# A change to a kernel

A Trainium2 kernel in Tile for eight cores. Each change is traced through the code before it is run; then its result is given, and at the end why.

## The inputs

From the reference program:

~~~python
D_MODEL = 1024
BATCH = 1
SEQ = 1024
DEPTH = 1
CHUNK = 64
SGU_CHUNK = 128
SGU_WIDTH = D_MODEL // 2
SGU_GROUPS = 4
SGU_GROUP_DIM = SGU_WIDTH // SGU_GROUPS
MLSTM_WIDTH = D_MODEL // 2
MLSTM_HEADS = 4
MLSTM_V_DIM = MLSTM_WIDTH // MLSTM_HEADS
MLSTM_QK_DIM = MLSTM_V_DIM // 2
QK_TOTAL = MLSTM_HEADS * MLSTM_QK_DIM
CONV_WIDTH = 4
MIX_WIDTH = SGU_WIDTH + MLSTM_WIDTH
IN_WIDTH = 2 * SGU_WIDTH + 2 * QK_TOTAL + 2 * MLSTM_WIDTH + 2 * MLSTM_HEADS
D_FF = ((8 * D_MODEL // 3 + 127) // 128) * 128
EPS = 1e-6
kernel_name = "hybrid_sgu_mlstm_macaron_block"
_drawn_inputs = setup_float32
def setup_float32(seed: int = 0) -> dict:
    key = jax.random.key(0)
    ks = jax.random.split(key, 24)
    def nrm(k, shape, scale):
        return jax.random.normal(k, shape, jnp.float32) * scale
    return {
        "x": nrm(ks[0], (BATCH, SEQ, D_MODEL), 1.0),
        "ffn1_norm": 1.0 + nrm(ks[1], (DEPTH, D_MODEL), 0.02),
        "ffn1_w_gate": nrm(ks[2], (DEPTH, D_MODEL, D_FF), D_MODEL ** -0.5),
        "ffn1_w_up": nrm(ks[3], (DEPTH, D_MODEL, D_FF), D_MODEL ** -0.5),
        "ffn1_w_down": nrm(ks[4], (DEPTH, D_FF, D_MODEL), D_FF ** -0.5),
        "mix_norm": 1.0 + nrm(ks[5], (DEPTH, D_MODEL), 0.02),
        "w_in": nrm(ks[6], (DEPTH, D_MODEL, IN_WIDTH), D_MODEL ** -0.5),
        "sgu_ln_g": 1.0 + nrm(ks[7], (DEPTH, SGU_WIDTH), 0.02),
        "sgu_ln_b": nrm(ks[8], (DEPTH, SGU_WIDTH), 0.02),
        "sgu_w": nrm(ks[9], (DEPTH, SGU_GROUPS, SGU_CHUNK, SGU_CHUNK), SGU_CHUNK ** -0.5),
        "sgu_b": 1.0 + nrm(ks[10], (DEPTH, SGU_GROUPS, SGU_CHUNK), 0.1),
        "conv_w": nrm(ks[11], (DEPTH, CONV_WIDTH, 2 * QK_TOTAL), CONV_WIDTH ** -0.5),
        "conv_b": nrm(ks[12], (DEPTH, 2 * QK_TOTAL), 0.02),
        "igate_b": nrm(ks[13], (DEPTH, MLSTM_HEADS), 0.1),
        "fgate_b": jnp.linspace(3.0, 6.0, MLSTM_HEADS, dtype=jnp.float32)[None, :]
                    + nrm(ks[14], (DEPTH, MLSTM_HEADS), 0.1),
        "mh_norm": 1.0 + nrm(ks[15], (DEPTH, MLSTM_WIDTH), 0.02),
        "w_out": nrm(ks[16], (DEPTH, MIX_WIDTH, D_MODEL), MIX_WIDTH ** -0.5),
        "ffn2_norm": 1.0 + nrm(ks[17], (DEPTH, D_MODEL), 0.02),
        "ffn2_w_gate": nrm(ks[18], (DEPTH, D_MODEL, D_FF), D_MODEL ** -0.5),
        "ffn2_w_up": nrm(ks[19], (DEPTH, D_MODEL, D_FF), D_MODEL ** -0.5),
        "ffn2_w_down": nrm(ks[20], (DEPTH, D_FF, D_MODEL), D_FF ** -0.5),
        "final_norm": 1.0 + nrm(ks[21], (D_MODEL,), 0.02),
    }
def setup_float32(seed=0):
    import zlib
    import numpy as np
    out = dict(_drawn_inputs(seed))
    spreads = {}
    factors = {'ffn1_norm': 5.295,
     'mix_norm': 3.153,
     'sgu_ln_g': 89.904,
     'sgu_ln_b': 94.918,
     'conv_b': 37.14,
     'igate_b': 200.0,
     'mh_norm': 200.0,
     'ffn2_norm': 36.043,
     'final_norm': 20.845,
     'sgu_b': 14.236}
    for name, (base, spread) in spreads.items():
        noise = np.random.default_rng([zlib.crc32(name.encode()), seed]).standard_normal(out[name].shape)
        drawn = base * np.exp(spread * noise) if base else spread * noise
        out[name] = __import__('jax').numpy.asarray(drawn.astype(out[name].dtype))
    for name, factor in factors.items():
        out[name] = (out[name] * factor).astype(out[name].dtype)
    return out
def setup_inputs():
    return {k: jnp.asarray(v).astype(jnp.bfloat16) for k, v in setup_float32(0).items()}
~~~

## The kernel

This version passes the check below. Parts that the changes do not touch are left out, as marked.

~~~python
import numpy as np
import ml_dtypes
from concourse import mybir, bass
from concourse.libnrt import (
    get_dma_mask_from_physical,
    PhysicalAddress,
    logical_to_physical_core_id,
)
BF = mybir.dt.bfloat16
F32 = mybir.dt.float32
ALU = mybir.AluOpType
ACTF = mybir.ActivationFunctionType
AX = mybir.AxisListType
POOL = mybir.EngineType.Pool
EPS = 1e-6
NT = 11
PIECES = ((0, 512), (512, 768), (768, 896), (896, 1024))
PIECES_M = ((0, 256), (256, 512), (512, 768), (768, 1024))
def input_shard_spec():
    s = {}
    for f in ("ffn1", "ffn2"):
        s[f + "_w_gate"] = (None, None, "hbm")
        s[f + "_w_up"] = (None, None, "hbm")
        s[f + "_w_down"] = (None, "hbm", None)
    s["x"] = (None, ("core_a", "core_b", "hbm"), None)
    return s
def _peer(arm, r):
    lg = arm.logical - arm.logical % 8 + r
    ph = logical_to_physical_core_id(lg, arm.node_id_4)
    pa = PhysicalAddress.from_phys(ph, node_id=arm.node_id_4)
    return pa, get_dma_mask_from_physical(arm.pa.phys, ph)
def kernel(tc, ins, outs):
    nc = tc.nc
    out = outs[0]
    def after(inst, other, why):
        tc.add_manual_dep(
            inst.ins,
            other.ins.name,
            mybir.DependencyInfo(
                mybir.DependencyClass.Sync, mybir.DependencyReason.DATA
            ),
            reason=why,
        )
# ... lines 44 to 72 left out
    ) as psum:
        def T(shape, dt, name, tag=None, bufs=1):
            if tag:
                return pool.tile(shape, dt, name=name, tag=tag, bufs=bufs)
            return pool.tile(shape, dt, name=name)
        cnt = [0]
        def PS(dt=F32):
            cnt[0] += 1
            n = "p%d" % cnt[0]
            if dt == F32:
                return psum.tile([128, 512], F32, name=n, tag="ps")
            return psum.tile([128, 1024], BF, name=n, tag="ps")
        xo = T([128, 1024], BF, "xo")
        xT = T([128, 2, 8, 128], BF, "xT")
        cb = T([128, 384], BF, "cb")
        ident, negm, ones = cb[:, 0:128], cb[:, 128:256], cb[:, 256:384]
        idf = T([4, 4], F32, "idf")
        tab = T([128, 32], F32, "tab")
        e4 = T([4, 132], F32, "e4")
        nsel = T([4, 768], BF, "nsel")
        half = T([128, 8], F32, "half")
        wg_ = T([128, 8, 1408], BF, "wg_")
        wu_ = T([128, 8, 1408], BF, "wu_")
        wd_ = T([128, NT, 1024], BF, "wd_")
        win = T([128, 8, 2568], BF, "win")
        wif = T([128, 8, 36], BF, "wif")
        hff = T([128, NT, 256], BF, "hff")
        recvP = T([128, 1024], BF, "recvP")
        halo = T([128, 8, 12], BF, "halo")
        stg = T([128, 8, 8], F32, "stg")
        cst = T([128, 8, 258], BF, "cst")
        allx = T([128, 7, 1026], BF, "allx")
        wz = hff[:, 0:2, :].rearrange("p a t -> p (a t)")
        nc.vector.memset(wz, 0.0)
        nc.vector.memset(half[:], -0.5)
        nc.sync.dma_start(out=xo[:], in_=ins["x"][0])
        wdma = []
        pace = [2]
        def wload(o, i, gate=None):
            d = nc.sync.dma_start(out=o, in_=i)
            if len(wdma) >= pace[0]:
                after(d, wdma[-pace[0]], "pace")
            if gate is not None:
                after(d, gate, "gate")
            wdma.append(d)
            return d
        def bc(dst, src):
            nc.sync.dma_start(out=dst, in_=src.partition_broadcast(128))
        def gload(name, src):
            g = T([128, 1024], BF, name, "gbt", 2)
            bc(g[:], src)
            return g
        def strided(dst, src):
            nc.sync.dma_start(
                out=dst, in_=src.rearrange("(c p) -> p c", p=128),
                allow_slow_non_contiguous=True,
            )
        nc.scalar.preload_act_table(ACTF.Sqrt)
# ... lines 131 to 134 left out
        cw = T([128, 4, 5], BF, "cw")
        lng = T([128, 512], BF, "lng")
        lnb = T([128, 512], BF, "lnb", "tE")
        bsb = T([128, 512], BF, "bsb", "tyb")
        mhn = T([128, 512], BF, "mhn", "tmhn")
        igb = T([36, 2], BF, "igb")
        pids = []
        def get_pid():
            pids.append(nc.sync.partition_id())
        small = [
            lambda: nc.sync.dma_start(out=sgw[:], in_=ins["sgu_w"][0].rearrange("g t s -> t g s")),
            lambda: nc.sync.dma_start(
                out=tab[:], in_=tab_d[bass.ds(pids[0], 1), :, :].rearrange("o p c -> (o p) c")),
            lambda: strided(cw[:, :, 0], ins["conv_w"][0, 0]),
            lambda: strided(cw[:, :, 1], ins["conv_w"][0, 1]),
            lambda: strided(cw[:, :, 2], ins["conv_w"][0, 2]),
            lambda: strided(cw[:, :, 3], ins["conv_w"][0, 3]),
            lambda: strided(cw[:, :, 4], ins["conv_b"][0]),
            lambda: bc(lng[:], ins["sgu_ln_g"][0]),
            lambda: bc(lnb[:], ins["sgu_ln_b"][0]),
            lambda: bc(bsb[:], ins["sgu_b"][0].rearrange("g t -> (g t)")),
            lambda: bc(mhn[:], ins["mh_norm"][0]),
            lambda: nc.sync.dma_start(out=idf[:], in_=idf_d[:, :]),
            lambda: nc.sync.dma_start(out=e4[:], in_=e4_d[:, :]),
            lambda: nc.sync.dma_start(out=nsel[:], in_=nsel_d[:, :]),
            lambda: nc.sync.dma_start(out=igb[0:4, 0:1], in_=ins["igate_b"][0].rearrange("(h o) -> h o", o=1)),
            lambda: nc.sync.dma_start(out=igb[32:36, 1:2], in_=ins["fgate_b"][0].rearrange("(h o) -> h o", o=1)),
        ]
        def ffn_w(f, ch, gates=None, order=0):
            gates = gates or {}
            G, U, Dn = (ins[f + s][0] for s in ("_w_gate", "_w_up", "_w_down"))
            j0, gu = 0, []
            for ci, w in enumerate((2, 2, 2, 2, 3)):
                c = slice(j0 * 128, (j0 + w) * 128)
                j0 += w
                if ci not in ch:
                    continue
                gu.append((wg_, G, c, ci))
                gu.append((wu_, U, c, ci))
            if order:
                gu.sort(key=lambda t: t[0] is wu_)
            for dst, src, c, ci in gu:
                wload(
                    dst[:, :, c], src[:, c].rearrange("(k p) c -> p k c", p=128), gates.get(ci)
                )
            k0 = 0
            for ci, w in enumerate((4, 4, 3)):
                if ci + 5 in ch:
                    wload(
                        wd_[:, k0 : k0 + w, :],
                        Dn[k0 * 128 : (k0 + w) * 128, :].rearrange(
                            "(k p) c -> p k c", p=128
                        ),
                        gates.get(5 + ci),
                    )
                k0 += w
        WI = ins["w_in"][0]
        def win_load(c0, c1, gate=None):
            return wload(
                win[:, :, c0:c1], WI[:, c0:c1].rearrange("(k p) c -> p k c", p=128), gate
            )
        def wo(k, n):
            return (wg_ if n == 0 else wu_)[:, k, 640:1152]
        def wo_load(k0, n, gate=None):
            wload(
                (wg_ if n == 0 else wu_)[:, k0 : k0 + 4, 640:1152],
                ins["w_out"][0, k0 * 128 : (k0 + 4) * 128, n * 512 : n * 512 + 512].rearrange(
                    "(k p) c -> p k c", p=128
                ),
                gate,
            )
        sqj = T([128, 1024], BF, "sqj")
        def norm_begin(name, xg=None):
            return [
                T([128, 5], F32, name + "ss"),
                T([128, 1024], BF, name + "xg", "xg") if xg is None else xg,
                name,
            ]
        def norm_sq(st, xin, i, pieces):
            ss, n = st[0], len(pieces)
            c = slice(*pieces[i])
            nc.scalar.activation(
                sqj[:, c], xin[:, c], ACTF.Square, scale=1.0 / 32, accum_out=ss[:, i : i + 1]
            )
            if i == 1:
                nc.gpsimd.tensor_scalar(
                    ss[:, 4:5], ss[:, 0:1], ss[:, 1:2], EPS, ALU.add, ALU.add
                )
            elif 1 < i < n - 1:
                nc.gpsimd.tensor_tensor(ss[:, 4:5], ss[:, 4:5], ss[:, i : i + 1], ALU.add)
        def norm_xg(st, xin, g, c0, c1):
            nc.vector.tensor_tensor(st[1][:, c0:c1], xin[:, c0:c1], g[:, c0:c1], ALU.mult)
        def norm_rstd(st, last, r=None):
            ss, xg, name = st
            if r is None:
                r = T([128, 1], F32, name + "r")[:]
            v = T([128, 1], F32, name + "u")
            nc.scalar.activation(v[:], ss[:, last : last + 1], ACTF.Sqrt, bias=ss[:, 4:5])
            st.append(r)
            return lambda: nc.vector.reciprocal(r, v[:])
        def warm(n):
            p = PS()
            for _ in range(n):
                nc.tensor.matmul(p[:], wz[:, 0:128], wz, start=True, stop=True)
        def diag_rstd(st):
            dr = T([128, 128], BF, st[2] + "dr", "dr")
            nc.vector.tensor_scalar(dr[:], ident, st[3], None, ALU.mult)
            return dr
        def norm_T(st, dst, x, gT, pgT):
            dr = diag_rstd(st)
            for k0, k1 in ((4, 8), (0, 4)):
                ph = PS()
                for k in range(k0, k1):
                    c = slice((k - k0) * 128, (k - k0) * 128 + 128)
                    nc.tensor.matmul(
                        ph[:, c], x[:, k * 128 : k * 128 + 128], dr[:], start=True, stop=True
                    )
                if k0 == 4:
                    nc.vector.tensor_copy(gT[:], pgT)
                    for k in range(k0, k1):
                        c = slice((k - k0) * 128, (k - k0) * 128 + 128)
                        t = nc.scalar.mul(dst[:, k, :], ph[:, c], gT[:, k : k + 1])
                else:
                    nc.vector.tensor_tensor(
# ... lines 259 to 263 left out
            return t
        def raw_T(st, dst, c0, c1, eng):
            k0, k1 = c0 // 128, c1 // 128
            pt = PS(BF)
            for k in range(k0, k1):
                c = slice((k - k0) * 128, (k - k0) * 128 + 128)
                nc.tensor.transpose(pt[:, c], st[1][:, k * 128 : k * 128 + 128], ident)
            src = pt[:, 0 : c1 - c0].rearrange("p (k t) -> p k t", k=k1 - k0)
            cp = nc.scalar.copy if eng == "act" else nc.vector.tensor_copy
            if eng == "later":
                return lambda: cp(dst[:, k0:k1, :], src)
            cp(dst[:, k0:k1, :], src)
        def scaled_T(st, dst, last=None):
# ... lines 277 to 280 left out
            for k in range(8):
                nc.tensor.matmul(
                    ph[k // 4][:, (k % 4) * 128 : (k % 4) * 128 + 128],
                    st[1][:, k * 128 : k * 128 + 128], dr[:], start=True, stop=True,
                )
            for q, cp in enumerate((nc.scalar.copy, nc.vector.tensor_copy)):
                t = cp(dst[:, q * 4 : q * 4 + 4, :], ph[q][:].rearrange("p (k t) -> p k t", k=4))
            return dr, t
        def ffn_mm(p, j, t0, t1, which=2, ks=range(8)):
            c = slice(j * 128, j * 128 + 128)
            for w, oo in ((wg_, 0), (wu_, 256)) if which == 2 else (((wg_, 0), (wu_, 256))[which],):
                for k in ks:
                    nc.tensor.matmul(
                        p[:, oo + t0 * 128 : oo + t1 * 128].rearrange(
                            "p (b t) -> p b t", b=t1 - t0
                        ),
                        w[:, k, c],
                        xT[:, t0:t1, k, :],
                        start=(k == ks[0]),
                        stop=(k == ks[-1]),
                    )
        def ffn_act(name, p, j):
            sg = pool.tile([128, 256], F32, name=name + "sg%d" % j, tag="sg", bufs=2)
            nc.scalar.activation(sg[:], p[:, 0:256], ACTF.Silu)
            nc.vector.tensor_tensor(hff[:, j, :], sg[:], p[:, 256:512], ALU.mult)
        def ffn_up(name, NS):
            ps = [PS() for _ in range(NS)]
            for which in range(2):
                for j in range(NS):
                    ffn_mm(ps[j], j, 0, 1, which, (4, 5, 6, 7, 0, 1, 2, 3))
            for j in range(NS):
                ffn_mm(ps[j], j, 1, 2)
                ffn_act(name, ps[j], j)
            for j in range(NS, NT):
                p = PS()
                ffn_mm(p, j, 0, 2)
                ffn_act(name, p, j)
                if j == NT - 2:
                    make_diag()
        def ffn_down(b, c0, c1):
            p = PS()
            for k in range(NT):
                nc.tensor.matmul(
                    p[:, 0 : c1 - c0],
                    hff[:, k, b * 128 : b * 128 + 128],
                    wd_[:, k, c0:c1],
                    start=(k == 0),
                    stop=(k == NT - 1),
                )
            return p
        shared = [recvP[:], halo[:], stg[:], cst[:], allx[:], xT[:, 1, :, :]]
        with tc.manual_schedule(engines={mybir.EngineType.PE, mybir.EngineType.Activation, mybir.EngineType.DVE, mybir.EngineType.SP, POOL}), tc.collective(replica_groups=[list(range(8))], shared_outs=shared, sems=18) as cc:
            s = cc.sems
            def pair_send(dst, src, sem, local=None):
                for arm in tc.SwitchCoreId([POOL], n=128):
                    cc.remote_dma(
                        dst, src, remote_sem=sem, pid=arm.pa.pnc ^ 1,
                        routing_id=arm.pa.rid, dma_engine_mask=0xFFFF, local_sem=local,
                    )
                    if local is not None:
                        cc.wait_inc(local, 16, acquire_for_writing=[src])
                return cc.wait_inc(sem, 16, acquire=[dst])
            def ffn(name, resid, sems, dst, nst, g, xr, up, mid=None, mid2=None, post=None, raw=None):
                up()
                nc.scalar.preload_act_table(ACTF.Sqrt)
                sp = T([128, 1024], BF, name + "sp", "sp")
                for n in range(2):
                    c = slice(n * 512, n * 512 + 512)
                    p = ffn_down(1, n * 512, n * 512 + 512)
                    cp = nc.scalar.copy(sp[:, c], p[:])
                    w = pair_send(recvP[:, c], sp[:, c], sems[n])
                if mid:
                    mid(cp)
                for n in range(2):
                    c = slice(n * 512, n * 512 + 512)
                    nc.vector.scalar_tensor_tensor(
                        xr[:, c], recvP[:, c], 0.5, resid[:, c], ALU.mult, ALU.add
                    )
                for i, (c0, c1) in enumerate(PIECES):
                    c = slice(c0, c1)
                    p = ffn_down(0, c0, c1)
                    nc.vector.scalar_tensor_tensor(
                        dst[:, c], p[:, 0 : c1 - c0], 0.5, xr[:, c], ALU.mult, ALU.add
                    )
                    norm_sq(nst, dst, i, PIECES)
                    norm_xg(nst, dst, g, c0, c1)
                    if raw is not None and i > 0:
                        raw_T(nst, raw, *PIECES[i - 1], "act" if i == 1 else "dve")
                    if mid2 and i == 0:
                        mid2()
                    if post:
                        post(i)
            warm(5)
            pgt = PS(BF)
            nc.tensor.transpose(pgt[:, 0:8], g8[:], ident[0:8, 0:8])
            warm(2)
            sta = norm_begin("n1a", xo)
            nc.vector.tensor_tensor_reduce(
                sqj[:, 0:512], xo[:, 0:512], xo[:, 0:512], 1.0 / 1024, EPS,
                ALU.mult, ALU.add, sta[0][:, 4:5],
            )
            nc.scalar.activation(
                sqj[:, 512:1024], xo[:, 512:1024], ACTF.Square, scale=1.0 / 32,
                accum_out=sta[0][:, 1:2],
            )
            r1 = norm_rstd(sta, 1)
            gT = T([128, 8], F32, "gT")
            r1()
            t_x = norm_T(sta, xT[:, 0, :, :], xo, gT, pgt[:, 0:8])
            pair_send(xT[:, 1, :, :], xT[:, 0, :, :], s[0], s[17])
            nc.gpsimd.memset(wif[:], 0.0)
            nc.gpsimd.memset(allx[:], 0.0)
            diag = T([128, 4, 5, 128], BF, "diag")
            def make_diag():
                for c in range(4):
                    nc.vector.tensor_tensor(
                        diag[:, c, :, :],
                        ident.unsqueeze(1).to_broadcast([128, 5, 128]),
                        cw[:, c, :].unsqueeze(2).to_broadcast([128, 5, 128]),
                        ALU.mult,
                    )
            ffn_w("ffn1", (0,))
            c1 = slice(256, 512)
            for k0, gate in ((0, None), (4, t_x)):
                wload(
                    wg_[:, k0 : k0 + 4, c1],
                    ins["ffn1_w_gate"][0][k0 * 128 : k0 * 128 + 512, c1].rearrange(
                        "(k p) c -> p k c", p=128
                    ),
                    gate,
                )
            wload(wu_[:, :, c1], ins["ffn1_w_up"][0][:, c1].rearrange("(k p) c -> p k c", p=128))
            pace[0] = 3
            ffn_w("ffn1", range(2, 6))
            get_pid()
            for f in small[2:7]:
                f()
            ffn_w("ffn1", range(6, 8))
            del small[2:7]
            win_load(512, 768)
            gm = gload("gm", ins["mix_norm"][0])
            for f in small:
                f()
            win_load(768, 1024)
            g2 = gload("g2", ins["ffn2_norm"][0])
            gb = T([36, 2], F32, "gb")
            mhh = T([128, 512], BF, "mhh")
            v1 = T([128, 4, 129], BF, "v1")
            hred = T([128, 4, 3], F32, "hred")
            negm4 = T([128, 512], BF, "negm4")
            wT = T([128, 4, 128], BF, "wT")
            Q = T([128, 512], BF, "Q")
            rsf = T([128, 4, 8], F32, "rsf")
            def mixer_consts(cp):
                win_load(2560, 2568, cp)
                for c0 in (1280, 1024, 1536, 1792, 0):
                    win_load(c0, c0 + 256)
                nc.vector.tensor_scalar(mhh[:], mhn[:], 0.5, None, ALU.mult)
                pw = PS(BF)
                for g in range(4):
                    nc.tensor.transpose(pw[:, g * 128 : g * 128 + 128], sgw[:, g, :], ident)
                nc.scalar.copy(wT[:], pw[:, 0:512].rearrange("p (g t) -> p g t", g=4))
                nc.gpsimd.memset(wT[64:128, :, 0:64], 0.0)
                nc.gpsimd.tensor_copy(gb[0:4, 0:1], igb[0:4, 0:1])
                nc.gpsimd.tensor_scalar(gb[32:36, 1:2], igb[32:36, 1:2], -1.0, None, ALU.mult)
                nc.gpsimd.memset(v1[:, :, 128:129], 1.0)
                nc.gpsimd.tensor_copy(
                    negm4[:].rearrange("p (h t) -> p h t", h=4),
                    negm.unsqueeze(1).to_broadcast([128, 4, 128]),
                )
                nc.gpsimd.tensor_copy(
                    wif[:].rearrange("p k (a c) -> p k a c", a=9)[:, :, 0:9:8, :],
                    win[:, :, 2560:2568].rearrange("p k (a c) -> p k a c", a=2),
                )
                nc.gpsimd.tensor_copy(rsf[:], tab[:, 24:32].unsqueeze(1).to_broadcast([128, 4, 8]))
            hr = T([128, 8, 128], BF, "hr", "hr")
            x1 = T([128, 1024], F32, "x1", "x1")
            st2 = norm_begin("n2")
            xr1 = T([128, 1024], F32, "xr1", "xr")
            def sgu_consts2():
                pq = PS()
                nc.tensor.matmul(pq[:], ident, bsb[:], start=True, stop=False)
                for g in range(4):
                    nc.tensor.matmul(
                        pq[:, g * 128 : g * 128 + 128], lnb[:, g * 128 : g * 128 + 128],
                        wT[:, g, :], start=False, stop=(g == 3),
                    )
                nc.scalar.copy(Q[:], pq[:])
            ffn("f1", xo, s[1:3], x1, st2, gm, xr1, lambda: ffn_up("f1", 2), mixer_consts, sgu_consts2, None, hr)
            r2 = norm_rstd(st2, 3)
            nc.scalar.preload_act_table(ACTF.Softplus)
            pv = PS()
            def pv_mm(k0, k1):
                for k in range(k0, k1):
                    nc.tensor.matmul(
                        pv[:], hr[:, k, :], win[:, k, 512:1024], start=(k == 0), stop=(k == 7)
                    )
            pv_mm(0, 6)
            ev = raw_T(st2, hr, 896, 1024, "later")
            r2()
            hT = T([128, 8, 128], BF, "hT")
            scaled_T(st2, hT, ev)
            pv_mm(6, 8)
            pg = PS()
            pr = PS()
            pst = PS()
            for k in range(8):
                nc.tensor.matmul(
                    pg[0:36, 0:128],
# ... lines 490 to 493 left out
            def qk_mm(c):
                for k in range(8):
                    nc.tensor.matmul(
                        pr[:, c * 128 : c * 128 + 128],
                        win[:, k, 1024 + c * 128 : 1152 + c * 128],
                        hT[:, k, :], start=(k == 0), stop=(k == 7),
                    )
# ... lines 501 to 507 left out
            nc.scalar.preload_act_table(ACTF.Gelu_apprx_tanh)
            gv = T([128, 512], F32, "gv", "gv")
            nc.scalar.activation(gv[:], pv[:], ACTF.Gelu_apprx_tanh, scale=st2[3])
            rows = T([4, 3, 128], F32, "rows")
            nc.vector.tensor_tensor_scan(rows[:, 1, :], e4[:, 4:132], fl[:], 0.0, ALU.mult, ALU.subtract)
            nc.vector.scalar_tensor_tensor(
                rows[:, 0, :], pg[0:4, 0:128], gb[0:4, 0:1], rows[:, 1, :], ALU.add, ALU.subtract
            )
            Mb = T([4, 128], BF, "Mb")
# ... lines 517 to 521 left out
            nc.tensor.matmul(
                pst[:, 0:8], e4[:, 4:132], st[:].rearrange("p j h -> p (j h)"),
                start=True, stop=True,
            )
            for j in range(3):
                nc.tensor.transpose(pst[:, 8 + 4 * j : 12 + 4 * j], rows[:, j, :], idf[:])
            sv = T([128, 20], F32, "sv")
            nc.vector.tensor_copy(sv[:], pst[:, 0:20])
            acol, bcol, mcol = sv[:, 8:12], sv[:, 12:16], sv[:, 16:20]
            inc = cc.remote_dma_broadcast_einops(
                stg[:], sv[:, 0:8], remote_sem=s[4], repeat="R p c -> S p R c",
            )
            cc.wait_inc(s[4], inc, acquire=[stg[:]])
            wgt = T([128, 4], F32, "wgt")
            nc.vector.tensor_tensor(wgt[:], acol, sv[:, 0:4], ALU.subtract)
            hs = T([128, 4, 3], BF, "hs")
            t_hs = nc.scalar.copy(hs[:], prv[:, :, 125:128])
            inc = cc.remote_dma_broadcast_einops(
                halo[:], hs[:].rearrange("p k t -> p (k t)"),
                remote_sem=s[3], repeat="R p c -> S p R c",
            )
            cc.wait_inc(s[3], inc, acquire=[halo[:]])
            pace[0] = 2
            win_load(256, 512, t_hs)
            win_load(2048, 2304)
            win_load(2304, 2560)
            bst = T([128, 6], F32, "bst")
            nc.vector.bn_stats(bst[:], gv[:])
            nc.vector.tensor_copy(qkr[:, 0:2, 4:132], prv[:, 0:2, :])
            nc.scalar.copy(qkr[:, 2:4, 4:132], prv[:, 2:4, :])
            nc.scalar.preload_act_table(ACTF.Exp)
            wge = T([128, 4], F32, "wge")
            nc.scalar.activation(wge[:], wgt[:], ACTF.Exp)
            pvm = PS()
            def v_mm(k0, k1):
                for k in range(k0, k1):
                    nc.tensor.matmul(
                        pvm[:], hT[:, k, :], win[:, k, 1536:2048], start=(k == 0), stop=(k == 7)
                    )
            v_mm(0, 8)
            lt, ng = tab[:, 8:16], tab[:, 16:24]
            def bh(a):
                return a.unsqueeze(1).to_broadcast([128, 4, 8])
            stv = stg[:].rearrange("p r (j h) -> p j h r", j=2)
            blm = T([128, 4, 8], F32, "blm")
            t3 = T([128, 4, 8], F32, "t3")
            pin = T([128, 4, 8], F32, "pin")
            hsel = T([128, 12, 8], F32, "hsel")
            nc.vector.tensor_tensor(
                hsel[:], halo[:].rearrange("p r c -> p c r"),
# ... lines 572 to 574 left out
            nc.vector.tensor_reduce(
                hred[:], hsel[:].rearrange("p (k t) r -> p k t r", k=4), AX.X, ALU.add
            )
            nc.vector.tensor_tensor(t3[:], stv[:, 0], bh(ng), ALU.add)
            nc.vector.tensor_copy(qkr[:, :, 1:4], hred[:])
            nc.vector.tensor_tensor_scan(
                pin[:].rearrange("p h r -> p (h r)"), rsf[:].rearrange("p h r -> p (h r)"),
                blm[:].rearrange("p h r -> p (h r)"), 0.0, ALU.mult, ALU.add,
            )
            nc.vector.tensor_tensor(t3[:], t3[:], blm[:], ALU.add)
            nc.vector.tensor_tensor(t3[:], t3[:], pin[:], ALU.subtract)
            mz = T([128, 4], F32, "mz")
            nc.vector.tensor_reduce(mz[:], t3[:], AX.X, ALU.max)
            nc.vector.tensor_scalar(mz[:], mz[:], 0.0, None, ALU.max)
            mp = T([128, 4], F32, "mp")
            nc.vector.tensor_tensor(mp[:], pin[:, :, 7], mz[:], ALU.add)
            q2 = T([128, 4, 128], BF, "q2")
            pcs_ = {}
            def conv(hf):
                pc = PS()
                for c in range(2):
                    ch = hf * 2 + c
                    nc.tensor.matmul(
                        pc[:, c * 128 : c * 128 + 128], diag[:, ch, 4, :], ones,
                        start=True, stop=False,
                    )
                    for j in (3, 2, 1, 0):
                        nc.tensor.matmul(
                            pc[:, c * 128 : c * 128 + 128], diag[:, ch, j, :],
                            qkr[:, ch, 1 + j : 129 + j], start=False, stop=(j == 0),
                        )
                pcs_[hf] = pc
            ths = {}
            def conv_tanh(hf):
                th = ths[hf] = T([128, 256], F32, "th%d" % hf)
                nc.scalar.activation(th[:], pcs_[hf][:, 0:256], ACTF.Tanh, scale=0.5)
            def conv_act(hf):
                pc, th = pcs_[hf], ths[hf]
                nc.vector.scalar_tensor_tensor(
                    q2[:, hf * 2 : hf * 2 + 2, :].rearrange("p c t -> p (c t)"),
                    th[:], 1.0, pc[:, 0:256], ALU.add, ALU.mult,
                )
            conv(1)
# ... lines 618 to 620 left out
            def u_mm(c, k0=0, k1=8):
                for k in range(k0, k1):
                    nc.tensor.matmul(
                        pu[:, c * 128 : c * 128 + 128], win[:, k, c * 128 : c * 128 + 128],
                        hT[:, k, :], start=(k == 0), stop=(k == 7),
                    )
# ... lines 627 to 638 left out
            for hh in range(2):
# ... lines 640 to 642 left out
                nc.vector.tensor_tensor(
                    t3r[ph], t3v, mzv.unsqueeze(2).to_broadcast([64, 2, 8]), ALU.subtract
                )
            nc.scalar.activation(alr[:], t3r[:], ACTF.Exp)
            conv_act(1)
            nc.vector.tensor_copy(mpb[:], mp[:])
            nc.vector.tensor_tensor(mpd[:], mpb[0:4, :], e4[:, 0:4], ALU.mult)
            nc.vector.tensor_reduce(mpc[:], mpd[:], AX.X, ALU.add)
            for r in (0, 1):
                nc.gpsimd.tensor_scalar(dg[:, 1, r, :], ident, alr[:, 1, r : r + 1], None, ALU.mult)
            nc.scalar.copy(v1[:, :, 0:128], pvm[:].rearrange("p (h v) -> p h v", h=4))
            conv_tanh(0)
            k2 = q2[:, 2:4, :]
            u_mm(0)
            for c in range(2):
                nc.tensor.transpose(pkt[:, c * 128 : c * 128 + 128], k2[:, c, :], ident)
            u_mm(1)
            u_mm(2, 0, 2)
# ... lines 661 to 667 left out
            C = T([128, 2, 129], BF, "C")
            pcs = [PS(), PS()]
            for p_ in range(2):
                nc.tensor.matmul(
                    pcs[p_][:, 0:258], kw[:, 2 * p_ : 2 * p_ + 2, :].rearrange("p h d -> p (h d)"),
                    v1[:, 2 * p_ : 2 * p_ + 2, :].rearrange("p h v -> p (h v)"),
                    start=True, stop=True,
                )
            nc.vector.tensor_copy(C[0:64, 0, :], pcs[0][0:64, 0:129])
            nc.scalar.copy(C[0:64, 1, :], pcs[1][0:64, 0:129])
            nc.vector.tensor_copy(C[64:128, 0, :], pcs[0][64:128, 129:258])
            t_c = nc.scalar.copy(C[64:128, 1, :], pcs[1][64:128, 129:258])
            inc = cc.remote_dma_broadcast_einops(
                cst[:], C[:].rearrange("p a v -> p (a v)"), remote_sem=s[5],
# ... lines 682 to 687 left out
            ffn_w("ffn2", (0, 1), order=1)
            pe_ = PS()
            nc.tensor.matmul(pe_[:], ident, negm4[:], start=True, stop=False)
            for h in range(4):
                c = slice(h * 128, h * 128 + 128)
                nc.tensor.matmul(pe_[:, c], nsel[:, c], Mt[:], start=False, stop=(h == 3))
            ps2 = PS()
            for p_ in range(2):
                c = slice(p_ * 128, p_ * 128 + 128)
                nc.tensor.matmul(
                    ps2[:, c], nsel[:, 512 + p_ * 128 : 640 + p_ * 128], Mt[:], start=True, stop=True
                )
            pss = [PS(), PS()]
            for hh in range(2):
                lo = 64 * hh
                for p_ in range(2):
                    nc.tensor.matmul(
                        pss[hh][:, p_ * 128 : p_ * 128 + 128], k2[lo : lo + 64, p_, :],
                        q2[lo : lo + 64, p_, :], start=True, stop=True,
                    )
            mv = T([128, 2], F32, "mv")
            nc.vector.bn_aggr(mv[:], bst[:])
            nc.vector.tensor_tensor(mt[:], mcol, mpb[:], ALU.max)
            lv = T([128, 1], F32, "lv")
            nc.vector.tensor_scalar(lv[:], mv[:, 1:2], EPS, None, ALU.add)
            lr = T([128, 1], F32, "lr")
            nc.gpsimd.tensor_tensor(lr[:], lv[:], half[:, 0:1], ALU.pow)
            vn = T([128, 512], BF, "vn", "tmhn")
            nc.vector.scalar_tensor_tensor(
                vn[:], gv[:], mv[:, 0:1], lng[:], ALU.subtract, ALU.mult
            )
            for hh in range(2):
                ph = slice(64 * hh, 64 * hh + 64)
                nc.vector.tensor_copy(mpr[ph], mp[ph].rearrange("p (a b) -> p a b", b=2)[:, :, hh])
            nc.vector.scalar_tensor_tensor(fle[:], bcol, -1.0, mt[:], ALU.mult, ALU.subtract)
            nc.vector.tensor_scalar(vn[:], vn[:], lr[:, 0:1], None, ALU.mult)
            for r in range(7):
                nc.vector.tensor_scalar(dg[:, 0, r, :], ident, alr[:, 0, r : r + 1], None, ALU.mult)
            for r in (2, 5, 6):
                nc.gpsimd.tensor_scalar(dg[:, 1, r, :], ident, alr[:, 1, r : r + 1], None, ALU.mult)
            for r in (3, 4):
                nc.scalar.mul(dg[:, 1, r, :], ident, alr[:, 1, r : r + 1])
            pP = PS()
            po_ = [None, PS()]
            def po_mm(n, k0, k1):
                c = slice(2048 + n * 256, 2304 + n * 256)
                for k in range(k0, k1):
                    nc.tensor.matmul(
                        po_[n][:, 0:256], hT[:, k, :], win[:, k, c], start=(k == 0), stop=(k == 7)
                    )
            u_mm(2, 2, 8)
            u_mm(3)
            nc.tensor.matmul(pP[:], ident, Q[:], start=True, stop=False)
            for g in range(4):
                c = slice(g * 128, g * 128 + 128)
                nc.tensor.matmul(pP[:, c], vn[:, c], wT[:, g, :], start=False, stop=(g == 3))
            E = T([128, 512], BF, "E", "tE")
            for h in range(4):
                c = slice(h * 128, h * 128 + 128)
                nc.scalar.activation(E[:, c], pe_[:, c], ACTF.Exp, bias=acol[:, h : h + 1])
            S2 = T([128, 256], BF, "S2")
            for p_ in range(2):
                c = slice(p_ * 128, p_ * 128 + 128)
                nc.scalar.activation(S2[:, c], ps2[:, c], ACTF.Exp, bias=mpr[:, p_ : p_ + 1])
            nc.scalar.activation(fl_[:], fle[:], ACTF.Exp)
            W = T([128, 512], BF, "W", "tW")
            E_ = E[:].rearrange("p (a b t) -> p a b t", a=2, b=2)
            W_ = W[:].rearrange("p (a b t) -> p a b t", a=2, b=2)
            for hh in range(2):
                nc.vector.scalar_tensor_tensor(
                    W_[:, :, hh, :], pss[hh][:, 0:256].rearrange("p (a t) -> p a t", a=2),
                    1.0 / 32, E_[:, :, hh, :], ALU.mult, ALU.mult,
                )
# ... lines 761 to 781 left out
            nc.vector.tensor_tensor(
                yT[:, 0:4, :].rearrange("p g t -> p (g t)"), pP[:], uT[:], ALU.mult
            )
            def pnh(h):
                return pn[h % 2][:, (h // 2) * 129 : (h // 2) * 129 + 129]
            for hh in range(2):
                lo = 64 * hh
                for p_ in range(2):
                    h = 2 * p_ + hh
                    nc.tensor.matmul(
                        pnh(h), W[:, h * 128 : h * 128 + 128], v1[:, h, :], start=True, stop=False
                    )
                    nc.tensor.matmul(
                        pnh(h), q2s[lo : lo + 64, p_, :], Cs[lo : lo + 64, p_, :],
                        start=False, stop=True,
                    )
            po_mm(0, 4, 8)
# ... lines 799 to 802 left out
            rs_ = T([128, 2, 2], F32, "rs_")
            nm = T([128, 512], F32, "nm", "gv")
            flv = fl_[:].rearrange("p (a b) -> p b a", b=2)
            def heads(a, hh):
                return a[:].rearrange("p (a b v) -> p a b v", a=2, b=2)[:, :, hh, :]
# ... lines 808 to 818 left out
            for hh in range(2):
# ... lines 820 to 827 left out
                nc.vector.scalar_tensor_tensor(
                    D2[:, hh, :], dnn[:, hh, :], EPS, dnn[:, hh, :], ALU.mult, ALU.mult
                )
                nc.vector.scalar_tensor_tensor(
                    D2[:, hh, :], ssn[:, hh, :], 1.0 / 128, D2[:, hh, :], ALU.mult, ALU.add
                )
                nc.gpsimd.tensor_tensor(rs_[:, hh, :], D2[:, hh, :], half[:, 0:2], ALU.pow)
            yb = T([128, 512], BF, "yb", "tyb")
            for hh in range(2):
# ... lines 837 to 840 left out
                nc.vector.scalar_tensor_tensor(
                    heads(yb, hh), heads(to, hh), 1.0, heads(nm, hh), ALU.add, ALU.mult
                )
            pw_o = [PS() for _ in PIECES_M]
            def wo_mm(i, k0, k1):
                c0, c1 = PIECES_M[i]
                n = c0 // 512
                for k in (4, 6, 5, 7)[k0 - 4 : k1 - 4] if k0 >= 4 else range(k0, k1):
                    nc.tensor.matmul(
                        pw_o[i][:, 0 : c1 - c0], yT[:, k, :],
                        wo(k, n)[:, c0 - n * 512 : c1 - n * 512],
                        start=(k == 0), stop=(k == 7),
                    )
            for i in range(3):
                wo_mm(i, 0, 4)
            pyt = [PS(BF), PS(BF)]
            def yb_T(hh):
                for p_ in range(2):
                    h = 2 * p_ + hh
                    nc.tensor.transpose(
                        pyt[hh][:, p_ * 128 : p_ * 128 + 128], yb[:, h * 128 : h * 128 + 128], ident
                    )
            yTv = yT[:, 4:8, :].rearrange("p (a b) t -> p b a t", b=2)
            yb_T(0)
            wo_mm(3, 0, 4)
            yb_T(1)
            for hh, cp in enumerate((nc.scalar.copy, nc.scalar.copy)):
                cp(yTv[:, hh], pyt[hh][:, 0:256].rearrange("p (a t) -> p a t", a=2))
            nc.scalar.preload_act_table(ACTF.Sqrt)
            x2 = T([128, 1024], F32, "x2", "xr")
            st3 = norm_begin("n3")
            hr2 = T([128, 8, 128], BF, "hr2", "hr")
            for i, (c0, c1) in enumerate(PIECES_M):
                if i == 0:
                    wo_mm(0, 4, 6)
                    wo_mm(1, 4, 6)
                wo_mm(i, 6 if i < 2 else 4, 8)
                c = slice(c0, c1)
                nc.vector.tensor_tensor(x2[:, c], pw_o[i][:, 0 : c1 - c0], x1[:, c], ALU.add)
                if i == 1:
                    nc.gpsimd.tensor_tensor(st3[1][:, c], x2[:, c], g2[:, c], ALU.mult)
                elif i < 3:
                    norm_xg(st3, x2, g2, c0, c1)
                if i == 2:
                    raw_T(st3, hr2, *PIECES_M[0], "act")
                if i > 0:
                    norm_sq(st3, x2, i - 1, PIECES_M)
            norm_sq(st3, x2, 3, PIECES_M)
            NS = 4
            ps_n = [PS() for _ in range(NS)]
            def raw_mm(w, o, k0, k1, j0=0, j1=NS):
                for j in range(j0, j1):
                    for k in range(k0, k1):
                        nc.tensor.matmul(
                            ps_n[j][:, o : o + 128], w[:, k, j * 128 : j * 128 + 128],
                            hr2[:, k, :], start=(k == 0), stop=(k == 7),
                        )
# ... lines 898 to 911 left out
            pb = PS()
            nc.tensor.matmul(pb[:, 0:128], ones, dr3[0][:], start=True, stop=True)
            rb = T([128, 128], F32, "rb")
            nc.vector.tensor_copy(rb[:], pb[:, 0:128])
            raw_mm(wu_, 256, 0, 8)
            def up2():
                for j in range(NS):
                    p = ps_n[j]
                    gs = pool.tile([128, 2, 128], F32, name="gs%d" % j, tag="gs", bufs=2)
# ... lines 921 to 926 left out
                for j in range(NS):
                    p = ps_n[j]
                    ffn_mm(p, j, 1, 2)
                    sg = pool.tile([128, 256], F32, name="f2sgp%d" % j, tag="sg", bufs=2)
                    nc.scalar.activation(sg[:, 0:128], p[:, 128:256], ACTF.Silu)
                    nc.vector.tensor_tensor(hff[:, j, 128:256], sg[:, 0:128], p[:, 384:512], ALU.mult)
                for j in range(NS, NT):
                    p = PS()
                    ffn_mm(p, j, 0, 2)
                    ffn_act("f2", p, j)
            ffn_w("ffn2", range(2, 8), {2: dr3[1]})
            gf = gload("gf", ins["final_norm"][:])
            x3f = T([128, 1024], F32, "x3f", "x1")
            U16 = mybir.dt.uint16
            y = T([128, 1026], BF, "y")
            stf = norm_begin("nf", y)
            def tail(i):
                c0, c1 = PIECES[i]
                end = i == len(PIECES) - 1
                if end:
                    norm_rstd(stf, i, y[:, 1024:1026].bitcast(F32))()
                    c1 += 2
                for arm in tc.SwitchCoreId([POOL], n=512):
                    me = arm.logical % 8
                    if me > 0:
                        pa, mask = _peer(arm, 0)
                        cc.remote_dma(
                            allx[:, me - 1, c0:c1].bitcast(U16), y[:, c0:c1].bitcast(U16),
                            remote_sem=s[8 + me], pid=pa.pnc, routing_id=pa.rid,
                            dma_engine_mask=mask, local_sem=s[16],
                        )
                        if end:
                            cc.wait_inc(
                                s[16], len(PIECES) * bin(mask).count("1"),
                                acquire_for_writing=[y[:]], block_collective=True,
                            )
                    elif end:
                        for m in range(1, 8):
# ... lines 965 to 967 left out
                            )
            ffn("f2", x2, s[7:9], x3f, stf, gf, x2, up2, None, None, tail)
            def blk(b):
                t = y if b == 0 else allx[:, b - 1, :]
                r = t[:, 1024:1026].bitcast(F32)
                nc.vector.tensor_scalar(t[:, 0:1024], t[:, 0:1024], r, None, ALU.mult)
                nc.sync.dma_start(
                    out=out[0, b * 128 : b * 128 + 128, :], in_=t[:, 0:1024],
                    cond=(pids[0] == 0), cond_hint=True,
                )
            for b in (0, 1, 4, 5, 2, 6, 3, 7):
                blk(b)
~~~

## The check

Each version is built for the chip and then run in the instruction-level simulator with its race detector on. The run must end, and the outputs must be finite and agree with the reference within bounds. A version can fail by a data race, a semaphore race, a deadlock, NaN or inf, wrong values, a read of memory that it has not written, or a refusal by the build. The simulator fills memory that was never written with NaN and refuses most reads of bytes that still belong to an earlier tile. Tile gives a tile its slot at its first write; tiles of one tag take their slots in the order in which the code first writes them, while other ready work may be reordered; a deadlock over slots is found when the kernel is built.

## Change 1, to the kernel above

~~~diff
--- before.py
+++ after.py
@@ -232,10 +232,10 @@
             nc.scalar.activation(v[:], ss[:, last : last + 1], ACTF.Sqrt, bias=ss[:, 4:5])
             st.append(r)
             return lambda: nc.vector.reciprocal(r, v[:])
-        def warm(n):
+        def warm(n, w=512):
             p = PS()
             for _ in range(n):
-                nc.tensor.matmul(p[:], wz[:, 0:128], wz, start=True, stop=True)
+                nc.tensor.matmul(p[:, 0:w], wz[:, 0:128], wz[:, 0:w], start=True, stop=True)
         def diag_rstd(st):
             dr = T([128, 128], BF, st[2] + "dr", "dr")
             nc.vector.tensor_scalar(dr[:], ident, st[3], None, ALU.mult)
@@ -315,8 +315,7 @@
                 p = PS()
                 ffn_mm(p, j, 0, 2)
                 ffn_act(name, p, j)
-                if j == NT - 2:
-                    make_diag()
+            make_diag()
         def ffn_down(b, c0, c1):
             p = PS()
             for k in range(NT):
@@ -370,10 +369,11 @@
                         mid2()
                     if post:
                         post(i)
-            warm(5)
+            warm(6)
             pgt = PS(BF)
             nc.tensor.transpose(pgt[:, 0:8], g8[:], ident[0:8, 0:8])
             warm(2)
+            warm(1, 256)
             sta = norm_begin("n1a", xo)
             nc.vector.tensor_tensor_reduce(
                 sqj[:, 0:512], xo[:, 0:512], xo[:, 0:512], 1.0 / 1024, EPS,
@@ -413,10 +413,10 @@
             pace[0] = 3
             ffn_w("ffn1", range(2, 6))
             get_pid()
-            for f in small[2:7]:
+            for f in small[2:7] + small[11:]:
                 f()
             ffn_w("ffn1", range(6, 8))
-            del small[2:7]
+            del small[11:], small[2:7]
             win_load(512, 768)
             gm = gload("gm", ins["mix_norm"][0])
             for f in small:
@@ -429,11 +429,10 @@
             hred = T([128, 4, 3], F32, "hred")
             negm4 = T([128, 512], BF, "negm4")
             wT = T([128, 4, 128], BF, "wT")
-            Q = T([128, 512], BF, "Q")
             rsf = T([128, 4, 8], F32, "rsf")
             def mixer_consts(cp):
                 win_load(2560, 2568, cp)
-                for c0 in (1280, 1024, 1536, 1792, 0):
+                for c0 in (1280, 1024, 1536, 1792, 0, 256):
                     win_load(c0, c0 + 256)
                 nc.vector.tensor_scalar(mhh[:], mhn[:], 0.5, None, ALU.mult)
                 pw = PS(BF)
@@ -457,16 +456,7 @@
             x1 = T([128, 1024], F32, "x1", "x1")
             st2 = norm_begin("n2")
             xr1 = T([128, 1024], F32, "xr1", "xr")
-            def sgu_consts2():
-                pq = PS()
-                nc.tensor.matmul(pq[:], ident, bsb[:], start=True, stop=False)
-                for g in range(4):
-                    nc.tensor.matmul(
-                        pq[:, g * 128 : g * 128 + 128], lnb[:, g * 128 : g * 128 + 128],
-                        wT[:, g, :], start=False, stop=(g == 3),
-                    )
-                nc.scalar.copy(Q[:], pq[:])
-            ffn("f1", xo, s[1:3], x1, st2, gm, xr1, lambda: ffn_up("f1", 2), mixer_consts, sgu_consts2, None, hr)
+            ffn("f1", xo, s[1:3], x1, st2, gm, xr1, lambda: ffn_up("f1", 2), mixer_consts, None, None, hr)
             r2 = norm_rstd(st2, 3)
             nc.scalar.preload_act_table(ACTF.Softplus)
             pv = PS()
@@ -542,12 +532,21 @@
             )
             cc.wait_inc(s[3], inc, acquire=[halo[:]])
             pace[0] = 2
-            win_load(256, 512, t_hs)
-            win_load(2048, 2304)
+            win_load(2048, 2304, t_hs)
             win_load(2304, 2560)
             bst = T([128, 6], F32, "bst")
             nc.vector.bn_stats(bst[:], gv[:])
+            mv = T([128, 2], F32, "mv")
             nc.vector.tensor_copy(qkr[:, 0:2, 4:132], prv[:, 0:2, :])
+            nc.vector.bn_aggr(mv[:], bst[:])
+            lv = T([128, 1], F32, "lv")
+            nc.gpsimd.tensor_scalar(lv[:], mv[:, 1:2], EPS, None, ALU.add)
+            lr = T([128, 1], F32, "lr")
+            nc.gpsimd.tensor_tensor(lr[:], lv[:], half[:, 0:1], ALU.pow)
+            vn = T([128, 512], BF, "vn", "tmhn")
+            nc.gpsimd.scalar_tensor_tensor(
+                vn[:], gv[:], mv[:, 0:1], lng[:], ALU.subtract, ALU.mult
+            )
             nc.scalar.copy(qkr[:, 2:4, 4:132], prv[:, 2:4, :])
             nc.scalar.preload_act_table(ACTF.Exp)
             wge = T([128, 4], F32, "wge")
@@ -705,22 +704,12 @@
                         pss[hh][:, p_ * 128 : p_ * 128 + 128], k2[lo : lo + 64, p_, :],
                         q2[lo : lo + 64, p_, :], start=True, stop=True,
                     )
-            mv = T([128, 2], F32, "mv")
-            nc.vector.bn_aggr(mv[:], bst[:])
             nc.vector.tensor_tensor(mt[:], mcol, mpb[:], ALU.max)
-            lv = T([128, 1], F32, "lv")
-            nc.vector.tensor_scalar(lv[:], mv[:, 1:2], EPS, None, ALU.add)
-            lr = T([128, 1], F32, "lr")
-            nc.gpsimd.tensor_tensor(lr[:], lv[:], half[:, 0:1], ALU.pow)
-            vn = T([128, 512], BF, "vn", "tmhn")
-            nc.vector.scalar_tensor_tensor(
-                vn[:], gv[:], mv[:, 0:1], lng[:], ALU.subtract, ALU.mult
-            )
             for hh in range(2):
                 ph = slice(64 * hh, 64 * hh + 64)
                 nc.vector.tensor_copy(mpr[ph], mp[ph].rearrange("p (a b) -> p a b", b=2)[:, :, hh])
             nc.vector.scalar_tensor_tensor(fle[:], bcol, -1.0, mt[:], ALU.mult, ALU.subtract)
-            nc.vector.tensor_scalar(vn[:], vn[:], lr[:, 0:1], None, ALU.mult)
+            nc.vector.scalar_tensor_tensor(vn[:], vn[:], lr[:, 0:1], lnb[:], ALU.mult, ALU.add)
             for r in range(7):
                 nc.vector.tensor_scalar(dg[:, 0, r, :], ident, alr[:, 0, r : r + 1], None, ALU.mult)
             for r in (2, 5, 6):
@@ -737,7 +726,7 @@
                     )
             u_mm(2, 2, 8)
             u_mm(3)
-            nc.tensor.matmul(pP[:], ident, Q[:], start=True, stop=False)
+            nc.tensor.matmul(pP[:], ident, bsb[:], start=True, stop=False)
             for g in range(4):
                 c = slice(g * 128, g * 128 + 128)
                 nc.tensor.matmul(pP[:, c], vn[:, c], wT[:, g, :], start=False, stop=(g == 3))
@@ -862,8 +851,9 @@
                     )
             yTv = yT[:, 4:8, :].rearrange("p (a b) t -> p b a t", b=2)
             yb_T(0)
-            wo_mm(3, 0, 4)
+            wo_mm(3, 0, 2)
             yb_T(1)
+            wo_mm(3, 2, 4)
             for hh, cp in enumerate((nc.scalar.copy, nc.scalar.copy)):
                 cp(yTv[:, hh], pyt[hh][:, 0:256].rearrange("p (a t) -> p a t", a=2))
             nc.scalar.preload_act_table(ACTF.Sqrt)
~~~

### Trace

1. Hunks in order.
 - `warm(n, w=512)` writes `p[:, 0:w]` from `wz[:, 0:w]`.
 - `make_diag()` moves from j == 9 to after the loop of `ffn_up`.
 - `warm(6)` replaces `warm(5)`, and `warm(1, 256)` adds one tile of PSUM tag `ps`.
 - `small[2:7] + small[11:]` are issued earlier, with a new `del`.
 - Tile `Q` and `sgu_consts2` go; `mid2` becomes `None`.
 - `win` columns 256:512 load in `mixer_consts`; the `t_hs` gate moves to 2048:2304.
 - `mv`, `lv`, `lr` and the first `vn` operation move up; `lv` and `vn` go to Pool. `vn` has tag `tmhn`.
 - The second `vn` operation adds `lnb` (tag `tE`).
 - `pP` starts from `bsb` (tag `tyb`) in place of `Q`.
 - `wo_mm(3, 0, 4)` is split around `yb_T(1)`.

2. Does the warm-up read or write anything undefined? `wz` is two rows of 256 from `hff`, so [128, 512], all zeroed by `nc.vector.memset(wz, 0.0)`. For w = 256 the output is 256 fp32 columns of one 2 KiB bank, with a moving operand of 256 columns. Each matmul has start and stop, and nobody reads `p`. The later `hff` write, in `ffn_act`, is ordered after these reads as an overwrite of the same tile.

3. Could the extra `ps` tile block PE? Around it the sequence is warm tile, `pgt`, warm tile, warm tile, then two `ph`. The warm tiles are read by nobody and are free once their own matmuls end. `pgt` stays until `nc.vector.tensor_copy(gT[:], pgT)`, which needs only the transpose. No tile here waits for one written later. The removal of `pq` takes one tile from the FFN's tail, along with the wait of PE on its ACT copy. That leaves the later sequence with the same order of first writes.

4. Does the late `make_diag()` leave `diag` unwritten? `ffn_up("f1", 2)` runs j = 2, ..., 10 and then makes all four `diag[:, c, :, :]`. The first printed reader is `conv(1)`, far after. Its inputs `ident` and `cw` are unchanged, with `cw` filled by entries 2 to 6. On DVE the neighbour before it is the product for j = 10, which waits for nothing from `diag`. `up2` is a separate function whose printed lines never call `make_diag`.

5. List arithmetic. There are 16 entries: 0 sgw, 1 tab, 2–6 cw, 7 lng, 8 lnb, 9 bsb, 10 mhn, 11 idf, 12 e4, 13 nsel, 14 and 15 igb. The early loop runs 2–6 and 11–15. `del small[11:], small[2:7]` deletes left to right, first leaving 0–10, then 0, 1, 7, 8, 9, 10. Had the order been reversed, the index 11 would have pointed past the shorter list; as written it does not. The remaining six run in `for f in small:`. Every entry runs once. `pids[0]` is needed only by entry 1, after `get_pid()`.

6. Is `win[:, :, 256:512]` still loaded once and before use? The tuple `(1280, 1024, 1536, 1792, 0, 256)` covers 0:512 and 1024:2048; 512:1024 were loaded before, 2560:2568 by the first call, 2048:2560 later. The readers of 256:512 are `u_mm(2)` and `u_mm(3)`, and the load is now earlier in code. It overwrites nothing live, since `win` has its own slot. The lost gate on `t_hs` therefore delays the transfer but protects no bytes.

7. Can the moved gate stop SP? `win_load(2048, 2304, t_hs)` waits for an ACT copy of `prv`, made from `win[:, k, 1024 + c*128 : ...]`, whose loads stand earlier on SP. The pace edges point only to earlier entries of `wdma`. `po_mm` reads 2048:2560 after both loads. No back edge forms.

8. New Pool operands. `lv` reads `mv[:, 1:2]` in SBUF with an immediate; `lr` reads `lv` and `half`, set by memset. `vn` reads `gv` (fp32, SBUF), `mv[:, 0:1]` as a [128, 1] pointer scalar, and `lng` (bf16, SBUF). The Trainium skill's PSUM page forbids GpSimd any PSUM operand; none is present, because `gv` was already evacuated by the Gelu activation. All tiles start at partition 0. The Trainium skill does not say whether this two-operation form exists on that engine, which stays a residual doubt about the build.

9. Data order for it: `bn_stats` writes `bst`, `bn_aggr` writes `mv`, then Pool follows in dependency. Each Pool core works on the same partitions through `lv`, `lr`, `vn`, and `lr` is consumed on DVE across engines with a tracked dependency. GPSIMD's warning about consecutive instructions concerns partitions written by a different core: `lr` reads `lv` in its own partition, so that case is absent.

10. Could Pool and DVE wait on each other, given manual order? Pool reaches these after the sends and `wait_inc` on `s[4]` and `s[3]`. Their peers' sends stand earlier in every core's program and need only `sv` and `hs`. DVE reaches `bn_aggr` after the copy of `prv[:, 0:2, :]`. DVE next needs `vn` at the second operation, well after Pool's work. Pool's later `dg` work needs `alr`, which depends on nothing after `vn`. No cycle appears in the printed lines.

11. Slots of shared tags. `vn` takes `tmhn` once `mhn` is done; the printed reader of `mhn` is `mhh` in `mixer_consts`, before. `lnb` now lives until the second `vn` operation. `E` takes `tE` on ACT afterwards in code, and that DVE operation needs `lr` and `vn`, not `E`. `bsb` lives until the first `pP` matmul; `yb` takes `tyb` later on DVE. PE reaches `pP` after `u_mm(3)`, needing no `yb`. Left-out lines might use those tags between; no verdict rests on that. `gv` is last read by Pool before `nm` takes its slot, with the release following that read.

12. Are the values equal? Before, `pP` = bsb + Σ lnb·wT + Σ vn·wT. Now vn' = vn·lr + lnb, and `pP` = bsb + Σ vn'·wT. `lnb` is broadcast over partitions, so lnb[s, g·128+v] depends on channel alone, matching `vn` with tokens on partitions. The only numerical change is where bf16 rounds: `lnb` is added before one rounding of `vn`, while the rounding of `Q` is gone. With gains near 90 and `lnb` near 2, that rounding is of the same relative size as before.

13. `pP` flags: `ident`·`bsb` with start covers 512 columns, then four groups of 128 accumulate. Bits are set by the first matmul, so each adds.

14. The split `wo_mm(3, 0, 2)`, `wo_mm(3, 2, 4)`: k = 0 starts, 1, 2, 3 add; stop comes at 7. Between them `yb_T(1)` transposes into `pyt[1]`, another bank. The PSUM page says a two-byte transpose clears the bits of its own bank; `pw_o[3]` is a different tile and two live tiles never share a bank. First-write order stays `pw_o[3]` before `pyt[1]`.

15. Weighing: no printed line yields a race, a cycle or an unwritten read. The riskiest access is the longer-lived `lnb` and `bsb` in shared tags, closed by `E` and `yb` being written after `vn` and `pP`. The doubt left is the Pool form of `scalar_tensor_tensor` and unseen tag users. The forecast is a pass.

Verdict before the run: it passes the check (chance of passing: 83 in 100).

### Result

The version was refused by the build.

~~~text
ValueError: I-1249: Engine Pool is invalid for TensorScalarPtr instruction. Must be DVE. A scalar_tensor_tensor runs only on the Vector engine (DVE), and the compiler refuses the program. Use nc.vector.scalar_tensor_tensor
~~~

## Trying a fix

Step 8 left open whether Pool takes this form. The message I-1249 settles it: Pool is invalid for `TensorScalarPtr`, which is the `nc.gpsimd.scalar_tensor_tensor` that first writes `vn`, moved there by the change. It must issue from DVE; every other printed `scalar_tensor_tensor` already does, so editing this one printed line suffices.

~~~diff
--- before.py
+++ after.py
@@ -545,5 +545,5 @@
             nc.gpsimd.tensor_tensor(lr[:], lv[:], half[:, 0:1], ALU.pow)
             vn = T([128, 512], BF, "vn", "tmhn")
-            nc.gpsimd.scalar_tensor_tensor(
+            nc.vector.scalar_tensor_tensor(
                 vn[:], gv[:], mv[:, 0:1], lng[:], ALU.subtract, ALU.mult
             )
~~~

The first `vn` operation now issues on DVE right after `bn_aggr`, needing only `gv`, `mv` and `lng`, so it waits for nothing from Pool. Its slot `tmhn` is free once `mhh` has read `mhn`. Pool keeps `lv` and `lr`, in forms printed before the change. What remains is a second fault hidden behind the refusal, such as an unseen user of `tE` or `tyb`; that seems unlikely. Chance of passing: 88 in 100.

The patched version passed the check.

The pass confirms that the build accepts the first `vn` operation on DVE and that no second fault of change 1 shows in the check; the patched version was not run on a chip. The patch cures the fault and adds no order of its own. It gives up one part of the change, this operation on Pool, while `lv` and `lr` stay there. No other printed Pool call has the refused form.

## Why change 1 failed

What decides is the rule that the build's message states: a `scalar_tensor_tensor` is accepted on the Vector engine alone. Operand memory, shapes and order play no part, and the refusal comes before any run. In the passing kernel the same operation was issued through `nc.vector`, and that choice of engine protected it.

On a chip. The build refuses this version, so no program exists and nothing reaches a chip.

The trace in hindsight. Step 8 met the place and left it: it tested memory, dtype and partitions of the operands and kept the engine's support for the form as a residual doubt. Step 15 repeated the doubt and still forecast a pass.

The printed code gave a warning. The other printed `scalar_tensor_tensor` calls stand on `nc.vector`, while the printed Pool compute calls of the passing kernel are `tensor_scalar`, `tensor_tensor`, `tensor_copy` and `memset`. That is a hint of an engine restriction, not a proof; the build settles it.

Step 10 is also wrong where it counts `wait_inc` on `s[4]` and `s[3]`, beside the sends, among the things that Pool must get past before the new work. By default `cc.wait_inc` executes nothing and holds no engine; later accesses to `stg` and `halo` wait. The correction leaves that step's conclusion standing, as the new Pool operations touch neither buffer. Step 1 is loose where it has `small[2:7]` issued earlier too: those entries already ran at that place, and only entries 11 to 15 move. Step 5 calls entry 1 the only user of `pids[0]`, which holds only within the list `small`; `blk` also reads it, long after `get_pid()`. Neither point bears on the result. In the patched version the first `vn` operation is off Pool, so what steps 9 to 11 say of Pool's part in it applies to the version before the patch.

To carry over. When a change moves an instruction from `nc.vector` to `nc.gpsimd`, check that this exact instruction form is allowed on Pool, apart from checking its operands' memory; a `scalar_tensor_tensor` is refused there.
